# A change to a kernel

A Trainium2 kernel in raw Bass. Each change is traced through the code before it is run; then its result is given, and at the end why.

## The inputs

From the reference program:

~~~python
D_MODEL = 1024
BATCH = 1
SEQ = 256
DEPTH = 2
CHUNK = 64
BLOCK = 128
N_META = 16
PAD_FRONT = BLOCK - N_META
HEAD_DIM = 64
SB_WIDTH = D_MODEL // 2
SB_HEADS = SB_WIDTH // HEAD_DIM
RWKV_WIDTH = D_MODEL // 2
RWKV_HEADS = RWKV_WIDTH // HEAD_DIM
DECAY_RANK = max(32, round(1.8 * D_MODEL ** 0.5 / 32) * 32)
AAA_RANK = max(32, round(1.8 * D_MODEL ** 0.5 / 32) * 32)
MV_RANK = max(32, round(1.3 * D_MODEL ** 0.5 / 32) * 32)
GATE_RANK = max(32, round(0.6 * D_MODEL ** 0.8 / 32) * 32)
RWKV_COLS = 3 * RWKV_WIDTH + DECAY_RANK + AAA_RANK + GATE_RANK
RWKV_SPLITS = (RWKV_WIDTH, RWKV_WIDTH + DECAY_RANK, 2 * RWKV_WIDTH + DECAY_RANK,
               3 * RWKV_WIDTH + DECAY_RANK, 3 * RWKV_WIDTH + DECAY_RANK + AAA_RANK)
RWKV_GN_EPS = 64e-5
SWA_Q_HEADS = 8
SWA_KV_HEADS = 2
SWA_GROUPS = SWA_Q_HEADS // SWA_KV_HEADS
SWA_WIDTH = SWA_Q_HEADS * HEAD_DIM
SWA_KV_WIDTH = SWA_KV_HEADS * HEAD_DIM
WINDOW = 128
WINDOW_CHUNKS = WINDOW // CHUNK
N_BRANCH = 3
~~~

The reference program's inputs, by name, type and shape:

~~~text
x: float32 [1, 256, 1024]
meta_tokens: float32 [16, 1024]
rel_bias: float32 [32, 8]
norm_mix: float32 [2, 1024]
w_in: float32 [2, 1024, 7200]
tshift_mu: float32 [2, 1824]
rwkv_w0: float32 [2, 512]
rwkv_w2: float32 [2, 64, 512]
rwkv_a0: float32 [2, 512]
rwkv_a2: float32 [2, 64, 512]
rwkv_g2: float32 [2, 160, 512]
rwkv_k_k: float32 [2, 512]
rwkv_k_a: float32 [2, 512]
rwkv_r_k: float32 [2, 8, 64]
rwkv_ln_g: float32 [2, 512]
rwkv_ln_b: float32 [2, 512]
vres_mu: float32 [1, 1024]
vres_w1: float32 [1, 1024, 32]
vres_w2: float32 [1, 32, 512]
vres_b: float32 [1, 512]
sinks: float32 [2, 8]
w_proj_a: float32 [2, 512, 1024]
w_proj_b: float32 [2, 512, 1024]
w_proj_c: float32 [2, 512, 1024]
w_out: float32 [2, 1024, 1024]
norm_ffn: float32 [2, 1024]
dense_w_gate: float32 [1, 1024, 3584]
dense_w_up: float32 [1, 1024, 3584]
dense_w_down: float32 [1, 3584, 1024]
moe_router: float32 [1, 1024, 8]
moe_w_gate: float32 [1, 8, 1024, 3584]
moe_w_up: float32 [1, 8, 1024, 3584]
moe_w_down: float32 [1, 8, 3584, 1024]
norm_final: float32 [1024]
~~~

## The kernel

This version passes the check below. Parts that the changes do not touch are left out, as marked.

~~~python
from contextlib import ExitStack
import numpy as np
import concourse.bass as bass
from concourse import mybir
F32 = mybir.dt.float32
F32R = mybir.dt.float32r
I32 = mybir.dt.int32
U32 = mybir.dt.uint32
ALU = mybir.AluOpType
ACT = mybir.ActivationFunctionType
AX = mybir.AxisListType
P = 128
D = 1024
KT = D // P
SEQ, META = 256, 16
T = SEQ + META
DEPTH = 2
# ... lines 18 to 25 left out
FF = 3584
FG = FF // 512
NE = 8
# ... lines 29 to 33 left out
NBUCKET = 32
LINE = 336
LINE_TOP = T - 1
RING = 3
DENSE_BLOCKS = (range(0, 4), range(4, FG))
# ... lines 39 to 44 left out
for _n, _w in (("ident", P), ("ones", P), ("headones", P), ("negsuffix", P), ("negones", P), ("negmask", P),
               ("before", P), ("sbmask", 432), ("level", 6 * P), ("strict", P), ("bd", P), ("incl", CH),
               ("stack", CH), ("reset", TP), ("iota", 2 * P), ("iota8", NE), ("bucket", LINE)):
    CONST_COLS[_n] = (_at, _w)
    _at += _w
NCONST = _at
# ... lines 51 to 58 left out
NPARAM = _at
PER_LAYER = dict(
    sq_done=2, proj_done=32, proj_copied=32, z_done=8, sp_done=8, arg_done=8, at_done=8, ya_done=4,
# ... lines 62 to 66 left out
for _f in range(FG):
# ... lines 68 to 70 left out
MOE_ORDER.append(("d", FG - 1))
def weight_chunks():
    out = []
    for l in range(DEPTH):
        for name, c0, n in (("Aq", 0, 512), ("Ak", 512, 512), ("Av", 1024, 512), ("Cq", COL_CQ, 512), ("Ckv", COL_CK, 256),
# ... lines 76 to 99 left out
def build_trunk(nc, x, meta, weights, experts, router, w2, a2, g2, vw1, vw2, rel_bias, consts, params, out):
    chunks = CHUNKS
    position = {(l, n): i for i, (l, n, _) in enumerate(chunks)}
    MOE0 = len(chunks)
    split_half, first_split = {}, {0: None, 1: None, "dense": None}
    halves = 0
    for l_, name, _ in chunks:
        if name[0] in "GPOD":
            stage = "dense" if name[0] == "D" else l_
            if first_split[stage] is None:
                first_split[stage] = halves
            split_half[(l_, name)] = halves
            halves += 2
    BASE = halves
    line = nc.dram_tensor("bias_line", (NE, CH, LINE), F32, kind="Internal").ap()
    with ExitStack() as ctx:
# ... lines 116 to 118 left out
        def S(name):
            if name not in sems:
                sems[name] = ctx.enter_context(nc.semaphore(name))
            return sems[name]
        def at(name, l, i):
            assert 0 <= i < PER_LAYER[name], name
            return l * PER_LAYER[name] + i + 1
        ring = [sb(f"ring{i}", [P, 4096]) for i in range(RING)]
        hT = sb("hT", [P, KT, T])
        at_xn = -(-nc.sbuf_base // 32) * 32
        xn = sb("xn", [P, KT, T + 1])
        cst = sb("cst", [P, NCONST])
        prm = sb("prm", [P, DEPTH, NPARAM])
# ... lines 132 to 136 left out
        router_sb = sb("router_sb", [P, KT, NE])
        relb = sb("relb", [NBUCKET, NE])
        lin = sb("lin", [NE, LINE])
# ... lines 140 to 158 left out
        WH = [pinned(f"WH{i}", [P, 2048], at1 + 4 * 2048 * 2 * i) for i in range(3)]
        WL = [pinned(f"WL{i}", [P, 2048], at1 + 4 * 2048 * (2 * i + 1)) for i in range(3)]
# ... lines 161 to 168 left out
        PS = ctx.enter_context(nc.psum_tensor("PS", [P, 8, 512], F32))
        def C(name, lo=0, n=None):
            o, w = CONST_COLS[name]
            return cst[:, o + lo:o + (w if n is None else lo + n)]
        def prm_col(l, name, i):
            o, w = PARAM_COLS[name]
            return prm[:, l, o + i:o + i + 1]
# ... lines 176 to 211 left out
        N_TILES = 15
        N_UNITS = (5, 4)
        def unit_tiles(l, u):
            lo, hi = N_TILES * u // N_UNITS[l], N_TILES * (u + 1) // N_UNITS[l]
            return range(lo, lo + 2), range(lo + 2, hi)
# ... lines 217 to 221 left out
        ENGINES = ("pe", "act", "dve")
        stage_no = dict.fromkeys(ENGINES, 0)
        def end_stage(eng, who):
            stage_no[who] += 1
            eng.drain().then_inc(S(f"{who}_stage"), 1)
            for other in ENGINES:
                if other != who:
# ... lines 229 to 235 stand in the diff
        for i in range(len(chunks)):
            total[i % RING] += 32
            landed_at.append(total[i % RING])
        landed_moe0 = list(total)
# ... lines 240 to 246 stand in the diff
            return n * HALVES + (first_half[(kind, f)] + half + 1 + BASE)
        half_chunk = [name for name in split_half for _ in range(2)]
        def after_half(events, l, name, half):
            return events.setdefault(split_half[(l, name)] + half + 2, [])
        def split_stage(work, first, count, events, done=0):
            for g in range(first, first + count + 2):
                if first + done <= g < first + count:
                    work(g)
                for do, *args in events.get(g, []):
                    do(*args)
        def at_half(events, kind, f, half, later):
            events.setdefault(min(first_half[(kind, f)] + half + later, HALVES - 1), [])
            return events[min(first_half[(kind, f)] + half + later, HALVES - 1)]
# ... lines 260 to 267 stand in the diff
            if before:
                before(eng, 0)
            with eng.Fori(0, NE - 1) as e:
                body(eng, e, e, 0, False)
            body(eng, NE - 1, NE - 1, 0, True)
            with overflow_branch(eng):
                with eng.Fori(0, PASSES - 1) as again:
                    if before:
                        before(eng, again + 1)
                    with eng.Fori(0, NE - 1) as e:
                        body(eng, e, again * NE + e + NE, again + 1, False)
                    body(eng, NE - 1, again * NE + (2 * NE - 1), again + 1, True)
# ... lines 280 to 284 left out
        def _(sp):
            def bias_tables():
                sp.wait_ge(S("lin_copied"), 1)
                sp.dma_start(line, bc(lin[:, :], [NE, CH, LINE], 1)).then_inc(S("line_stored"), 16)
                sp.wait_ge(S("line_stored"), 16)
                def toeplitz(dst, head0, r0, rows, unit_step, units, n):
                    src = bass.AP(tensor=line.tensor, offset=head0 * CH * LINE + r0,
                                  ap=[[LINE - 1, rows], [unit_step * CH * LINE, units], [1, n]])
                    sp.dma_start(dst, src).then_inc(S("bias_ready"), 16)
                for j2 in range(2):
                    rows = slice(64 * j2, 64 * j2 + 64)
                    toeplitz(bias0[rows, :, :], j2, LINE_TOP - META, 64, 2, 4, 80)
                    toeplitz(biasb[rows, :, :], j2, LINE_TOP - 64, 64, 2, 4, P)
                    for c in range(1, NXC):
                        toeplitz(biasm[rows, c - 1, :, :], j2, LINE_TOP - META - 64 * c, 64, 2, 4, META)
                for j in range(4):
                    toeplitz(biasq[16 * j:16 * j + 16, :, :], j, LINE_TOP, META, 4, 2, META)
# ... lines 302 to 314 stand in the diff
                    o = CHUNK_AT[(l, name)] + half * P * 4 * width
                    src = weights[o:o + P * 4 * width].rearrange("(p n) -> p n", p=P)
                    sp.dma_start(buf[:, half * 4 * width:(half + 1) * 4 * width], src).then_inc(S(f"landed{i % RING}"), 16)
            for_all_experts(sp, expert_loads)
            for h in range(2):
                sp.wait_ge(S("out_copied"), 2 * h + 2)
                sp.dma_start(out[0, h * P:(h + 1) * P, :], ostage[:, h, :]).then_inc(S("out_stored"), 16)
            sp.wait_ge(S("out_stored"), 32)
        @block.tensor
        def _(pe):
            def chunk(l, name):
                i = position[(l, name)]
                pe.wait_ge(S(f"landed{i % RING}"), landed_at[i])
                return ring[i % RING]
            def release(ins):
                ins.then_inc(S("chunk_used"), 1)
            def k8(buf, n=512):
                return buf[:, 0:8 * n].rearrange("p (k n) -> p k n", k=8)
            def three_products(o, lh, ll, rh, rl, first, last):
                pe.matmul(o, lh, rh, start=first, stop=False, skip_group_check=True)
# ... lines 335 to 342 stand in the diff
                wh, wl = half_ready(g)
                if before:
                    before()
                for dt in range(4):
                    for i in range(4):
                        k, c = 4 * half + i, slice(i * 512 + dt * P, i * 512 + dt * P + P)
                        ins = three_products(PS[:, bank0 + dt, 0:T], wh[:, c], wl[:, c], xh(k), xl(k), k == 0, k == KT - 1)
                ins.then_inc(S("w_used"), 1)
            def rows_half(l, name, half, xh, xl, first, last, before=None, mid=None):
                g = split_half[(l, name)] + half
                wh, wl = half_ready(g)
                for d_ in range(KT):
                    if before:
                        before(d_)
                    for i in range(2):
                        k, c = 2 * half + i, slice(i * D + d_ * P, i * D + d_ * P + P)
                        ins = three_products(PS[:, d_, 0:T], wh[:, c], wl[:, c], xh(k), xl(k), first and i == 0, last and i == 1)
# ... lines 360 to 369 left out
            def column_tiles(l, name, widths, n0, first):
                buf = k8(chunk(l, name))
                c = 0
                for i, m in enumerate(widths):
                    n = n0 + i
                    if n >= 8 and first + i >= 8:
                        pe.wait_ge(S("proj_copied"), at("proj_copied", l, n - 8))
# ... lines 377 to 379 left out
                                        start=(k == 0), stop=(k == KT - 1))
                    c += m
                    ins.then_inc(S("proj_done"), 1)
                release(spare())
            pe.wait_ge(S("setup_x"), 64)
            for k in range(KT):
                pe.transpose(PS[:, k, 0:META], xin[0:META, 0, k * P:(k + 1) * P], C("ident")[0:META, 0:META])
# ... lines 387 to 395 stand in the diff
                end_stage(pe, "pe")
                column_tiles(l, "Aq", [P] * 4, 0, 0)
                column_tiles(l, "Ak", [P] * 4, 4, 4)
                buf = k8(chunk(l, "Av"))
                for t, (t0, n) in enumerate(((0, P), (P, P), (2 * P, T - 2 * P))):
                    pe.wait_ge(S("proj_copied"), at("proj_copied", l, t))
                    for k in range(KT):
# ... lines 403 to 408 stand in the diff
                        pe.wait_ge(S("at_done"), at("at_done", l, h - 2))
                    p, r, b = h // 2, 64 * (h % 2), 2 * (h % 2)
                    kh, qh = kA[:, p], qA[:, h]
                    pe.matmul(PS[:, b, 0:T], kh[:, 0:P], qh[:, 0:T], start=True, stop=False, skip_group_check=True)
                    pe.matmul(PS[:, b + 1, 0:144], kh[:, P:2 * P], qh[:, P:T], start=True, stop=False, skip_group_check=True)
                    pe.matmul(PS[:, b + 1, 144:160], kh[:, 2 * P:3 * P], qh[:, 2 * P:T], start=False, stop=False,
                              skip_group_check=True).then_inc(S("z_done"), 1)
                def window_tile(i):
# ... lines 417 to 419 left out
                    if i >= 2:
                        pe.wait_ge(S("proj_copied"), at("proj_copied", l, 11 + i - 2))
# ... lines 422 to 463 left out
                def projection_tile(t):
# ... lines 465 to 467 left out
                    if t >= 3:
                        pe.wait_ge(S("proj_copied"), at("proj_copied", l, 17 + t - 3))
# ... lines 470 to 473 left out
                    for c, m, lo in parts:
                        for k in range(KT):
                            ins = pe.matmul(PS[lo:lo + m, 5 + t % 3, 0:T], chunk_bufs[name][:, k, c:c + m], xn[:, k, 1:T + 1],
# ... lines 477 to 745 left out
            def turn_hidden(n, f):
                pe.wait_ge(S("e_h"), n * FG + (f + 1))
                for q in range(4):
                    ins = pe.transpose(PS[:, 6, q * P:(q + 1) * P], MH[:, q * P:(q + 1) * P], C("ident"))
                ins.then_inc(S("e_ht"), 1)
            def half_products(n, j):
                kind, f = MOE_ORDER[j // 2]
# ... lines 753 to 760 stand in the diff
                        k = 4 * half + i
                        x_, w_ = slice(k * SLOTS, (k + 1) * SLOTS), slice(i * 512, (i + 1) * 512)
                        ins = three_products(o, XGH[:, x_], XGL[:, x_], WH[s_][:, w_], WL[s_][:, w_], k == 0, k == KT - 1)
                else:
                    if half == 0:
                        pe.wait_ge(S("e_htl"), n * FG + (f + 1))
                    for i in range(2):
                        q = 2 * half + i
                        for hf in range(2):
                            x_, w_ = slice(q * P, (q + 1) * P), slice(i * D + hf * 512, i * D + hf * 512 + 512)
                            ins = three_products(PS[:, 4 + hf, :], HTH[f % 2][:, x_], HTL[f % 2][:, x_], WH[s_][:, w_], WL[s_][:, w_],
                                                 f == 0 and q == 0, f == FG - 1 and q == 3)
                ins.then_inc(S("w_used"), 1)
            def expert_products(pe, e, n, run, last):
                for j in range(1, HALVES):
# ... lines 776 to 785 left out
                    if (kind, f, half) == ("d", FG - 2, 0):
                        turn_hidden(n, FG - 1)
                        gather(n + run + 2)
                pe.wait_ge(S("e_xgl"), n + run + 2)
                if not last:
# ... lines 791 to 798 left out
            def first_gather(pe, run):
                gather(run * (NE + 1) + 1)
                pe.wait_ge(S("e_xgl"), run * (NE + 1) + 1)
                half_products(run * NE, 0)
            for_all_experts(pe, expert_products, first_gather)
# ... lines 804 to 810 left out
                                           C("ident"))
                    ins.then_inc(S("out_turned"), 1)
        @block.scalar
        def _(act):
            def a(ins):
                link(act, ins, "act_chain")
            n_dma = [0]
# ... lines 818 to 829 stand in the diff
                ld(wwa[64:P, :], a2[l])
                ld(wg0[:, :], g2[l, 0:P, :])
                ld(wg1[:, :], g2[l, P:P + 32, :])
            low_rank(0, load)
            load(vw1_sb[:, :, :], vw1[0].rearrange("(k p) n -> p k n", p=P))
            load(vw2_sb[:, :], vw2[0])
            load(router_sb[:, :, :], router[0].rearrange("(k p) n -> p k n", p=P))
            assert n_dma[0] == N_SETUP, n_dma
# ... lines 838 to 849 stand in the diff
                b = position[name] % RING
                if g % 2 == 0:
                    act.wait_ge(S(f"landed{b}"), landed_at[position[name]])
                if g >= 3:
                    act.wait_ge(S("w_used"), g - 2)
                act.activation(WH[g % 3][:, :], ring[b][:, 2048 * (g % 2):2048 * (g % 2) + 2048], ACT.Copy).then_inc(S("w_hi"), 1)
            def norm(l, which, fill=()):
                act.activation(SQ[:, :, :], hT[:, :, :], ACT.Square).then_inc(S("sq_done"), 1)
# ... lines 858 to 863 left out
            def copies(l, n0, dsts, scale=1.0, first=0):
                for i, dst in enumerate(dsts):
# ... lines 866 to 869 left out
                    for d_, s_ in dst(src):
                        if ins is not None:
                            a(ins)
                        ins = act.activation(d_, s_, ACT.Copy, scale=scale)
                    ins.then_inc(S("proj_copied"), 1)
            for l in range(DEPTH):
                norm(l, 0)
                end_stage(act, "act")
                copies(l, 0, [lambda s, p=p: [(qA[0:64, 2 * p, :], s[0:64]), (qA[64:P, 2 * p + 1, :], s[64:P])] for p in range(4)], QS)
                copies(l, 4, [lambda s, p=p: [(kA[:, p, 0:T], s)] for p in range(4)], 1.0, 4)
# ... lines 880 to 885 stand in the diff
                    act.wait_ge(S("z_done"), at("z_done", l, h))
                    if h >= 2:
                        act.wait_ge(S("sp_done"), at("sp_done", l, h - 2))
                    act.activation(uA[:, s, 0:T], PS[:, b, 0:T], ACT.Abs)
                    a(act.activation(uA[:, s, T:432], PS[:, b + 1, 0:160], ACT.Abs))
                    a(act.activation(uA[:, s, :], uA[:, s, :], ACT.Exp, scale=-1.0))
                    act.activation(uA[:, s, :], uA[:, s, :], ACT.Ln, bias=1.0).then_inc(S("u_done"), 1)
# ... lines 893 to 908 left out
                act.activation(vW[0:80, 0, :], PS[0:80, 6, 0:P], ACT.Copy)
                act.activation(vW[:, 1:4, :], PS[:, 6, P:4 * P].rearrange("p (a b) -> p a b", b=P), ACT.Copy).then_inc(S("c_vtc"), 1)
                def projected(t):
# ... lines 912 to 917 left out
                    act.activation(dst, PS[0:rows, 5 + t % 3, 0:T], ACT.Copy).then_inc(S("proj_copied"), 1)
                for u in range(N_UNITS[l]):
# ... lines 920 to 928 left out
                    if meta_q or u == 0:
                        rows, w = (META, P) if meta_q else (80, 512)
                        act.activation(pTC[0:rows, :, :].rearrange("p a b -> p (a b)")[:, 0:w], PS[0:rows, 2, 0:w], ACT.Copy)\
                            .then_inc(S("c_tc"), 1)
                    else:
                        act.activation(pTC[:, :, :].rearrange("p a b -> p (a b)"), PS[:, 2, :], ACT.Copy)
                        act.activation(pTm[0:META, :, :].rearrange("p a b -> p (a b)"), PS[0:META, 3, :], ACT.Copy)\
# ... lines 936 to 939 left out
                    if meta_q:
                        act.activation(yC[:, :, 0:META], PS[:, 4, 0:64].rearrange("p (a b) -> p a b", b=META), ACT.Copy).then_inc(S("c_yc"), 1)
                    else:
                        t0 = META + CH * u
                        act.activation(yC[:, :, t0:t0 + CH], PS[:, 4, 0:256].rearrange("p (a b) -> p a b", b=CH), ACT.Copy)\
# ... lines 945 to 959 left out
                act.activation(GT[:, :, PADC:TP], PS[:, 0:4, 0:T], ACT.Copy).then_inc(S("w_ev"), 1)
                if l:
                    act.wait_ge(S("v_mm"), 1)
                    act.activation(PX[0:32, 1, PADC:TP], PS[0:32, 4, 0:T], ACT.Copy).then_inc(S("v_ev"), 1)
# ... lines 964 to 970 left out
                for i in range(3):
# ... lines 972 to 974 left out
                    for n in ((0, 1, 2), (3, 4, 5), (6, 7))[i]:
                        act.wait_ge(S("eg_done"), 8 * l + n + 1)
                        act.activation(EG[:, n, :], PS[:, n % 4, 0:T], ACT.Copy).then_inc(S("eg_copied"), 1)
                end_stage(act, "act")
                for c in range(NCH):
                    cc = slice(c * CH, (c + 1) * CH)
                    def copy(name, s_, o, src, scale=1.0):
                        act.activation(o[:, 2 * s_:2 * s_ + 2, :], src.rearrange("p (a b) -> p a b", a=2), ACT.Copy, scale=scale)\
                            .then_inc(S(f"r{s_}_{name}"), 1)
                    def keys_rows(s_):
                        act.wait_ge(*W("mm", s_, l, c))
                        copy("vc", s_, Vst, PS[:, 4 * s_ + 2, 0:P])
                        act.activation(BT[:, 2 * s_:2 * s_ + 2, :], PS[:, 4 * s_ + 1, 0:256].rearrange("p (a b) -> p a b", a=2), ACT.Copy)
                        act.activation(HT[:, 2 * s_:2 * s_ + 2, :], PS[:, 4 * s_ + 1, 256:512].rearrange("p (a b) -> p a b", a=2), ACT.Copy)
# ... lines 989 to 1002 left out
                    def result(s_):
                        act.wait_ge(*W("y", s_, l, c))
                        act.activation(Y[:, 2 * s_:2 * s_ + 2, cc], PS[:, 4 * s_ + 1, 0:P].rearrange("p (a b) -> p a b", a=2), ACT.Copy)\
# ... lines 1006 to 1010 left out
                    act.activation(kr[:, :, 0, :], KK[:, :, cc], ACT.Copy)
                    act.activation(kr[:, :, 1, :], R[:, :, cc], ACT.Copy).then_inc(S("r_kr"), 1)
# ... lines 1013 to 1019 left out
                high_half(first_split[l])
                act.wait_ge(S("n_e"), at("n_e", l, 0))
                act.activation(K[:, :, PADC:TP], K[:, :, PADC:TP], ACT.Sqrt).then_inc(S("n_s"), 1)
                high_half(first_split[l] + 1)
                end_stage(act, "act")
                act.activation(YH[0][:, :, :], yA[:, :, :], ACT.Copy).then_inc(S("x_hi"), 1)
# ... lines 1026 to 1028 left out
                high_half(first_split[l] + 2)
                act.activation(XH[:, 0:4, :], xn[:, 0:4, 1:T + 1], ACT.Copy).then_inc(S("x_hi"), 1)
                act.activation(XH[:, 4:8, :], xn[:, 4:8, 1:T + 1], ACT.Copy).then_inc(S("x_hi"), 1)
                for b, y in ((1, R[:, :, PADC:TP]), (2, yC[:, :, :])):
                    act.activation(YH[b][:, :, :], y, ACT.Copy).then_inc(S("x_hi"), 1)
                def gates(b, h):
                    act.wait_ge(S("w_used"), split_half[(l, f"G{b}{h}")] + 2)
# ... lines 1036 to 1038 left out
                def merged_high(h):
                    act.wait_ge(S("m_sum"), 2 * l + h + 1)
                    act.activation(XH[:, 4 * h:4 * h + 4, :], MG[:, 4 * h:4 * h + 4, :], ACT.Copy).then_inc(S("x_hi"), 1)
# ... lines 1042 to 1047 left out
                split_stage(high_half, first_split[l], 18, events, 3)
# ... lines 1049 to 1052 left out
                norm(l, 1, [first_split["dense"] + i for i in range(3)] if l == 0 else ())
                end_stage(act, "act")
                if l == 0:
                    act.activation(FXH[:, 0:4, :], xn[:, 0:4, 1:T + 1], ACT.Copy).then_inc(S("fx_hi"), 1)
                    act.activation(FXH[:, 4:8, :], xn[:, 4:8, 1:T + 1], ACT.Copy).then_inc(S("fx_hi"), 1)
                    def silu(f):
                        act.wait_ge(S("w_used"), split_half[(0, f"DG{f}")] + 2)
# ... lines 1060 to 1062 left out
                    def hidden_high(f):
                        q = 4 * (f % 4)
                        act.wait_ge(S("f_h"), f + 1)
                        act.activation(FHH[:, q:q + 4, :], HF[:, q:q + 4, :], ACT.Copy).then_inc(S("f_hi"), 1)
                    events = {}
                    for f in range(FG):
                        after_half(events, l, f"DG{f}", 1).append((silu, f))
                        after_half(events, l, f"DU{f}", 1).append((hidden_high, f))
                    split_stage(high_half, first_split["dense"], 6 * FG, events, 3)
                    end_stage(act, "act")
            act.wait_ge(S("q_turn"), 1)
            for t in range(2):
                ins = act.activation(hnT[:, t, :].rearrange("p (a b) -> p a b", a=2), PS[:, 1 + 2 * t:3 + 2 * t, :], ACT.Copy)
# ... lines 1076 to 1079 left out
            def expert_high(n, j):
                b = (MOE0 + j // 2) % RING
                if j % 2 == 0:
                    act.wait_ge(S(f"landed{b}"), n * (32 * PER_BUF) + (landed_moe0[b] + 32 * (j // 2 // RING + 1)))
                act.wait_ge(S("w_used"), n * HALVES + (j - 2 + BASE))
                act.activation(WH[(BASE + j) % 3][:, :], ring[b][:, 2048 * (j % 2):2048 * (j % 2) + 2048], ACT.Copy).then_inc(S("w_hi"), 1)
            def gathered_high(act, wait_for):
                act.wait_ge(S("e_xg"), wait_for)
                act.activation(XGH[:, :].rearrange("p (a b) -> p a b", a=2), PS[:, 2:4, :], ACT.Copy).then_inc(S("e_xgh"), 1)
            def expert_highs(act, e, n, run, last):
# ... lines 1090 to 1092 left out
                def hidden_high(f):
                    act.wait_ge(S("e_ht"), n * FG + (f + 1))
                    act.activation(HTH[f % 2][:, :], PS[:, 6, :], ACT.Copy).then_inc(S("e_hth"), 1)
                def scatter_rows(f):
                    act.wait_ge(S("e_st"), n + 1)
                    act.activation(SELT[:, :], PS[:, 7, 0:SEQ], ACT.Copy).then_inc(S("e_stc"), 1)
                events = {}
                for f in range(FG):
                    at_half(events, "g", f, 1, 2).append((gate, f))
                    at_half(events, "u", f, 1, 5 if f < FG - 1 else 3).append((hidden_high, f))
                at_half(events, "u", 3, 1, 4).append((scatter_rows, 3))
                for j in range(3, HALVES):
# ... lines 1105 to 1107 left out
                gathered_high(act, n + run + 2)
                if not last:
                    expert_high(n + 1, 0)
                    expert_high(n + 1, 1)
                act.wait_ge(S("w_used"), used(n, "d", FG - 1))
                act.activation(YE[:, :].rearrange("p (a b) -> p a b", a=2), PS[:, 4:6, :], ACT.Copy).then_inc(S("e_y"), 1)
                if not last:
                    expert_high(n + 1, 2)
            def first_highs(act, run):
                for j in range(3):
                    expert_high(run * NE, j)
                gathered_high(act, run * (NE + 1) + 1)
            for_all_experts(act, expert_highs, first_highs)
            end_stage(act, "act")
            norm(DEPTH, 0)
            for t in range(4):
                act.wait_ge(S("out_turned"), t + 1)
                act.activation(ostage[:, t // 2, 512 * (t % 2):512 * (t % 2) + 512], PS[:, 1 + t, :], ACT.Copy).then_inc(S("out_copied"), 1)
        @block.gpsimd
        def _(pool):
# ... lines 1128 to 1138 stand in the diff
                    cc = slice(c * CH, (c + 1) * CH)
                    if c:
                        for s_ in range(2):
                            pool.wait_ge(*W("mm", s_, l, c - 1))
                    block_diagonal(Bbd, AI[:, :, cc])
                    block_diagonal(Hbd, K[:, :, cc])
                    block_diagonal(VTbd, V[:, :, cc]).then_inc(S("r_bd"), 1)
                    if c:
# ... lines 1147 to 1162 stand in the diff
                link(dve, ins, "dve_chain")
            tt = lambda o, a_, b_, op: dve.tensor_tensor(o, a_, b_, op)
# ... lines 1165 to 1175 stand in the diff
                dve.wait_ge(S("rt_done"), 2 * l + which + 1)
                v(dve.reciprocal(rstd[:, :], rstd[:, :]))
                for k in range(KT):
                    ins = dve.scalar_tensor_tensor(xn[:, k, 1:T + 1], hT[:, k, :], prm_col(min(l, DEPTH - 1), gain, k), rstd[:, :],
                                                   ALU.mult, ALU.mult)
                return ins
            for l in range(DEPTH):
# ... lines 1183 to 1188 stand in the diff
                for h in range(8):
                    s, b = h % 2, 2 * (h % 2)
                    dve.wait_ge(S("u_done"), 8 * l + h + 1)
                    if h >= 2:
                        dve.wait_ge(S("arg_done"), at("arg_done", l, h - 2))
                    dve.scalar_tensor_tensor(spA[:, s, 0:T], PS[:, b, 0:T], 0.0, uA[:, s, 0:T], ALU.max, ALU.add)
                    v(dve.scalar_tensor_tensor(spA[:, s, T:432], PS[:, b + 1, 0:160], 0.0, uA[:, s, T:432], ALU.max, ALU.add))
                    tt(spA[:, s, :], spA[:, s, :], C("sbmask"), ALU.mult).then_inc(S("sp_done"), 1)
# ... lines 1197 to 1203 left out
                for u in range(5):
# ... lines 1205 to 1224 left out
                    v(tt(mC[0:m, 0:w], mC[0:m, 0:w], prm[0:m, l, o:o + w], ALU.max))
                    tt(mC[0:m, 4:4 + w], prm[0:m, l, o:o + w], mC[0:m, 0:w], ALU.subtract)
                    tt(sv, sv, bc(mC[0:m, 0:w], [m, w, n], 2), ALU.subtract).then_inc(S("c_m"), 1)
# ... lines 1228 to 1237 left out
                def mix(X_, rows, mus, sem=None):
                    w = X_.shape[1]
                    d_ = DD[0:rows, 0:w, PADC:TP]
                    v(tt(d_, X_[0:rows, :, PADC - 1:TP - 1], X_[0:rows, :, PADC:TP], ALU.subtract))
# ... lines 1242 to 1254 left out
                else:
                    v(tt(SQ_v[:, :, :], xn[:, :, 0:T], xn[:, :, 1:T + 1], ALU.subtract))
# ... lines 1257 to 1262 left out
                if l:
                    v(tt(SV[:, :, TR], VF[:, :, TR], V[:, :, TR], ALU.subtract))
# ... lines 1265 to 1293 left out
                tt(LW[:, :, :], LWG[:, :, :], LW[:, :, :], ALU.subtract).then_inc(S("g_done"), 1)
# ... lines 1295 to 1308 left out
                for c in range(NCH):
# ... lines 1310 to 1314 left out
                    def start(s_):
# ... lines 1316 to 1318 left out
                        signal(tt(t2, bc(C("ident"), [P, 2, P], 1), t2, ALU.subtract), "tt", s_)
# ... lines 1320 to 1326 left out
                    def power(s_, w):
                        dve.wait_ge(*W("p", s_, l, c, w))
                        signal(tt(PW[:, 2 * s_:2 * s_ + 2, :], bc(C("ident"), [P, 2, P], 1),
                                  PS[:, 4 * s_ + 2, 0:256].rearrange("p (a b) -> p a b", a=2), ALU.subtract), "pw", s_)
# ... lines 1331 to 1361 left out
                def operand_low(n, lo, x_, hi):
                    dve.wait_ge(S("x_hi"), 7 * l + n)
                    tt(lo, x_, hi.bitcast(F32), ALU.subtract).then_inc(S("x_lo"), 1)
                low_half(first_split[l])
                low_half(first_split[l] + 1)
                operand_low(1, YL[0][:, :, :], yA[:, :, :], YH[0][:, :, :])
                low_half(first_split[l] + 2)
# ... lines 1369 to 1373 left out
                def gated(b, h):
# ... lines 1375 to 1377 left out
                    else:
                        dve.wait_ge(S("w_used"), split_half[(l, f"P{b}")] + 2)
# ... lines 1380 to 1386 left out
                def merged_low(h):
                    q = slice(4 * h, 4 * h + 4)
                    dve.wait_ge(S("x_hi"), 7 * l + 6 + h)
                    tt(ML[:, q, :], MG[:, q, :], XH[:, q, :].bitcast(F32), ALU.subtract).then_inc(S("x_lo"), 1)
                def residual(h):
                    q = slice(4 * h, 4 * h + 4)
                    dve.wait_ge(S("w_used"), split_half[(l, f"O{h}")] + 2)
                    v(tt(hT[:, q, :], hT[:, q, :], PS[:, q, 0:T], ALU.add))
# ... lines 1395 to 1402 left out
                split_stage(low_half, first_split[l], 18, events, 3)
# ... lines 1404 to 1406 left out
                if l == 0:
                    for i in range(2):
                        dve.wait_ge(S("fx_hi"), i + 1)
                        q = slice(4 * i, 4 * i + 4)
                        tt(XL[:, q, 1:T + 1], xn[:, q, 1:T + 1], FXH[:, q, :].bitcast(F32), ALU.subtract).then_inc(S("fx_lo"), 1)
                    def hidden(f):
                        dve.wait_ge(S("w_used"), split_half[(0, f"DU{f}")] + 2)
# ... lines 1414 to 1416 left out
                    def hidden_low(f):
                        q = 4 * (f % 4)
                        dve.wait_ge(S("f_hi"), f + 1)
                        tt(FHL[:, q:q + 4, :], HF[:, q:q + 4, :], FHH[:, q:q + 4, :].bitcast(F32), ALU.subtract).then_inc(S("f_lo"), 1)
                    def down(last, h):
                        q = slice(4 * h, 4 * h + 4)
                        dve.wait_ge(S("w_used"), split_half[(0, f"DD{last}")] + 2)
                        tt(hT[:, q, :], hT[:, q, :], PS[:, q, 0:T], ALU.add).then_inc(S("f_acc"), 1)
                    events = {}
                    for f in range(FG):
# ... lines 1427 to 1431 left out
                    split_stage(low_half, first_split["dense"], 6 * FG, events)
# ... lines 1433 to 1440 left out
            for t in range(2):
                v(tt(MR[:, 176 + t:177 + t], MR[:, 113 + 8 * t:114 + 8 * t], MR[:, 112 + 8 * t:113 + 8 * t], ALU.subtract))
# ... lines 1443 to 1464 left out
            dve.wait_ge(S("route_flag"), 1)
            end_stage(dve, "dve")
            slots = MR[:, 64:64 + 2 * (NE + 1)].rearrange("p (t e) -> p t e", t=2)
            gates = MR[:, 32:48].rearrange("p (t e) -> p t e", t=2)
            def v_e(wait_for, ins):
                ins.then_inc(S("e_chain"), 1)
                dve.wait_ge(S("e_chain"), wait_for)
# ... lines 1472 to 1479 stand in the diff
                    v_e(n * steps + (i + 1), ins)
                dve.memset(small[:, 59:60], 0.0).then_inc(S("e_free"), 1)
                link_e(0, dve.tensor_copy(MR[:, 164:166], gates[:, :, bass.ds(e, 1)]))
                link_e(1, dve.tensor_copy(MR[:, 160:162], slots[:, :, bass.ds(e, 1)]))
                for t in range(2):
                    ins = dve.tensor_scalar(SEL[:, 2 + t, :], C("iota", 0, SLOTS), MR[:, 160 + t:161 + t], MR[:, 164 + t:165 + t],
                                            ALU.is_equal, ALU.mult)
                ins.then_inc(S("e_selg"), 1)
                link_e(2, dve.tensor_copy(MR[:, 162:164], slots[:, :, bass.ds(e + 1, 1)]))
                dve.wait_ge(S("e_xg"), n + run + 1)
                select_next(S("e_sel"))
                def hidden(f):
                    dve.wait_ge(S("w_used"), used(n, "u", f))
                    dve.wait_ge(S("e_s"), n * FG + (f + 1))
                    tt(MH[:, :], MS[:, :], PS[:, 2 * (f % 2) + 1, :], ALU.mult).then_inc(S("e_h"), 1)
                def hidden_low(f):
                    dve.wait_ge(S("e_hth"), n * FG + (f + 1))
                    tt(HTL[f % 2][:, :], PS[:, 6, :], HTH[f % 2][:, :].bitcast(F32), ALU.subtract).then_inc(S("e_htl"), 1)
                events = {}
                for f in range(FG):
                    at_half(events, "u", f, 1, 2).append((hidden, f))
                    at_half(events, "u", f, 1, 5 if f < FG - 1 else 3).append((hidden_low, f))
                for j in range(3, HALVES):
# ... lines 1503 to 1505 left out
                gathered_low(n + run + 2)
                if not last:
# ... lines 1508 to 1511 left out
                for i, b in enumerate((2, 6)):
                    o = halves(hT[:, 4 * i:4 * i + 4, META:T])
                    ins = tt(o, o, PS[:, b:b + 2, :].rearrange("p a (b n) -> p a b n", b=2), ALU.add)
                link_e(3, ins)
            def gathered_low(wait_for):
                dve.wait_ge(S("e_xgh"), wait_for)
                tt(XGL[:, :].rearrange("p (a b) -> p a b", a=2), PS[:, 2:4, :], XGH[:, :].bitcast(F32).rearrange("p (a b) -> p a b", a=2),
                   ALU.subtract).then_inc(S("e_xgl"), 1)
# ... lines 1520 to 1523 left out
            def first_select(dve, run):
                if not (isinstance(run, int) and run == 0):
                    ins = dve.tensor_scalar(slots, slots, -float(SLOTS), None, ALU.add)
                    ins.then_inc(S("p_chain"), 1)
                    dve.wait_ge(S("p_chain"), run * 2)
                dve.tensor_copy(MR[:, 162:164], slots[:, :, 0]).then_inc(S("p_chain"), 1)
                dve.wait_ge(S("p_chain"), run * 2 + 1)
                select_next(S("e_sel"))
                for j in range(3):
                    expert_low(run * NE, j)
                gathered_low(run * (NE + 1) + 1)
            for_all_experts(dve, expert_hidden, first_select)
# ... lines 1536 to 1538 left out
def constant_array():
    c = np.zeros((P, NCONST), np.float32)
# ... lines 1541 to 1571 left out
    put("iota8", np.tile(np.arange(NE)[None], (P, 1)))
    n = np.maximum(LINE_TOP - np.arange(LINE), 0)
    large = 16 + (np.log(np.maximum(n, 1).astype(np.float32) / np.float32(16)) / np.float32(np.log(8.0)) * np.float32(16)).astype(np.int32)
    bucket = np.where(n < 16, n, np.minimum(large, NBUCKET - 1))
    put("bucket", np.arange(NBUCKET)[:, None] == bucket[None])
# ... lines 1577 to 1634 left out
def expert_array(a):
    gate, up = [a[n][0].reshape(NE, 2, 4, P, FG, 512).transpose(0, 4, 1, 3, 2, 5).reshape(NE, FG, 2, P, 2048)
                for n in ("moe_w_gate", "moe_w_up")]
    down = a["moe_w_down"][0].reshape(NE, FG, 2, 2, P, D).transpose(0, 1, 2, 4, 3, 5).reshape(NE, FG, 2, P, 2048)
    out = np.empty((NE, len(MOE_ORDER), 2, P, 2048), np.float32)
    for i, (kind, f) in enumerate(MOE_ORDER):
        out[:, i] = {"g": gate, "u": up, "d": down}[kind][:, f]
    return out.reshape(NE, 2 * len(MOE_ORDER), P, 2048)
_PLAIN = ["x", "meta_tokens"]
_PLAIN_SMALL = ["moe_router", "rwkv_w2", "rwkv_a2", "rwkv_g2", "vres_w1", "vres_w2", "rel_bias"]
def kernel(**inputs):
# ... lines 1646 to 1653 left out
    given += [("consts", constant_array()), ("params", parameter_array(a))]
# ... lines 1655 to 1661 left out
~~~

## The check

Each version is built for the chip and then run in the instruction-level simulator with its race detector on. The run must end, and the outputs must be finite and agree with the reference within bounds. A version can fail by a data race, a semaphore race, a deadlock, NaN or inf, wrong values, a read of memory that it has not written, or a refusal by the build. The simulator fills memory that was never written with NaN and refuses most reads of bytes that still belong to an earlier tile.

## Change 1, to the kernel above

~~~diff
--- before.py
+++ after.py
@@ -229,7 +229,7 @@
                     eng.wait_ge(S(f"{other}_stage"), stage_no[who])
         def bc(v, shape, axis):
             return v.unsqueeze(axis).broadcast_to(shape)
-        N_SETUP = 10
+        N_SETUP = 9
         block = ctx.enter_context(nc.Block())
         landed_at = []
         total = [0] * RING
@@ -240,7 +240,6 @@
         assert len(MOE_ORDER) % RING == 0
         PER_BUF = len(MOE_ORDER) // RING
         HALVES = 2 * len(MOE_ORDER)
-        POOL_COLS = 640
         assert HALVES % 3 == 0
         first_half = {key: 2 * i for i, key in enumerate(MOE_ORDER)}
         def used(n, kind, f, half=1):
@@ -260,8 +259,7 @@
         def expert_loads(sp, e, n, run, last):
             for i in range(len(MOE_ORDER)):
                 b = (MOE0 + i) % RING
-                for lo in ("w_lo_dve", "w_lo_pool"):
-                    sp.wait_ge(S(lo), n * HALVES + (2 * i - 2 * RING + 2 + BASE))
+                sp.wait_ge(S("w_lo"), n * HALVES + (2 * i - 2 * RING + 2 + BASE))
                 for half in range(2):
                     sp.dma_start(ring[b][:, 2048 * half:2048 * half + 2048], experts[e, 2 * i + half, :, :]).then_inc(S(f"landed{b}"), 16)
         def for_all_experts(eng, body, before=None):
@@ -302,13 +300,12 @@
             sp.wait_ge(S("setup_x"), 64)
             for i, (l, name, width) in enumerate(chunks):
                 buf = ring[i % RING]
-                if i == RING:
+                if i == RING + 2:
                     bias_tables()
                 if i >= RING:
                     last = chunks[i - RING][:2]
                     if last in split_half:
-                        for lo in ("w_lo_dve", "w_lo_pool"):
-                            sp.wait_ge(S(lo), split_half[last] + 2)
+                        sp.wait_ge(S("w_lo"), split_half[last] + 2)
                     else:
                         sp.wait_ge(S("chunk_used"), sum(c[:2] not in split_half for c in chunks[:i - RING + 1]))
                 for half in range(2):
@@ -335,8 +332,7 @@
                 pe.matmul(o, ll, rh, start=False, stop=False, skip_group_check=True)
                 return pe.matmul(o, lh, rl, start=False, stop=last, skip_group_check=True)
             def half_ready(g):
-                pe.wait_ge(S("w_lo_dve"), g + 1)
-                pe.wait_ge(S("w_lo_pool"), g + 1)
+                pe.wait_ge(S("w_lo"), g + 1)
                 return WH[g % 3], WL[g % 3]
             def columns_half(l, name, half, bank0, xh, xl, before=None):
                 g = split_half[(l, name)] + half
@@ -387,9 +383,6 @@
                 for t in range(2):
                     ins = pe.transpose(PS[:, k, META + t * P:META + (t + 1) * P], xin[:, 1 + t, k * P:(k + 1) * P], C("ident"))
                 ins.then_inc(S("in_turned"), 1)
-            pe.wait_ge(S("setup"), 16 * N_SETUP)
-            pe.wait_ge(S("in_copied"), 1)
-            pe.matmul(PS[0:NE, 0, 0:LINE], relb[:, :], C("bucket")[0:NBUCKET, :], start=True, stop=True).then_inc(S("line_done"), 1)
             end_stage(pe, "pe")
             for l in range(DEPTH):
                 norm(l, 0)
@@ -403,6 +396,10 @@
                         ins = pe.matmul(PS[0:n, t, :], xn[:, k, 1 + t0:1 + t0 + n], buf[:, k, :], start=(k == 0), stop=(k == KT - 1))
                     ins.then_inc(S("proj_done"), 1)
                 release(spare())
+                if l == 0:
+                    pe.wait_ge(S("setup"), 16 * N_SETUP)
+                    pe.wait_ge(S("proj_copied"), at("proj_copied", l, 7))
+                    pe.matmul(PS[0:NE, 7, 0:LINE], relb[:, :], C("bucket")[0:NBUCKET, :], start=True, stop=True).then_inc(S("line_done"), 1)
                 end_stage(pe, "pe")
                 def zscores(h):
                     if h >= 2:
@@ -753,8 +750,7 @@
                 half, s_ = j % 2, (BASE + j) % 3
                 if (kind, f, half) == ("g", 1, 0):
                     pe.wait_ge(S("e_free"), n + 1)
-                pe.wait_ge(S("w_lo_dve"), n * HALVES + (j + 1 + BASE))
-                pe.wait_ge(S("w_lo_pool"), n * HALVES + (j + 1 + BASE))
+                pe.wait_ge(S("w_lo"), n * HALVES + (j + 1 + BASE))
                 if kind in "gu":
                     o = PS[:, 2 * (f % 2) + (kind == "u"), :]
                     for i in range(4):
@@ -818,12 +814,12 @@
             def load(dst, src):
                 act.dma_start(dst, src).then_inc(S("setup"), 16)
                 n_dma[0] += 1
-            act.dma_start(cst[:, 0:P], consts[:, 0:P]).then_inc(S("setup_x"), 16)
+            act.dma_start(cst[:, 0:2 * P], consts[:, 0:2 * P]).then_inc(S("setup_x"), 16)
             act.dma_start(xin[0:META, 0, :], meta).then_inc(S("setup_x"), 16)
             for t in range(2):
                 act.dma_start(xin[:, 1 + t, :], x[0, t * P:(t + 1) * P, :]).then_inc(S("setup_x"), 16)
-            load(cst[:, P:NCONST], consts[:, P:NCONST])
-            load(prm[:, :, :], params.rearrange("l p n -> p l n"))
+            act.dma_start(prm[:, :, :], params.rearrange("l p n -> p l n")).then_inc(S("setup_p"), 16)
+            load(cst[:, 2 * P:NCONST], consts[:, 2 * P:NCONST])
             load(relb[:, :], rel_bias)
             def low_rank(l, ld):
                 ld(wwa[0:64, :], w2[l])
@@ -838,12 +834,7 @@
             act.wait_ge(S("setup_x"), 64)
             for k in range(KT):
                 act.wait_ge(S("in_turned"), k + 1)
-                ins = act.activation(hT[:, k, :], PS[:, k, 0:T], ACT.Copy)
-                if k == 0:
-                    ins.then_inc(S("in_copied"), 1)
-            act.wait_ge(S("line_done"), 1)
-            act.activation(lin[:, :], PS[0:NE, 0, 0:LINE], ACT.Copy).then_inc(S("lin_copied"), 1)
-            act.wait_ge(S("setup"), 16 * N_SETUP)
+                act.activation(hT[:, k, :], PS[:, k, 0:T], ACT.Copy)
             end_stage(act, "act")
             def high_half(g):
                 name = half_chunk[g]
@@ -880,6 +871,10 @@
                 for t, n in enumerate((P, P, T - 2 * P)):
                     act.wait_ge(S("proj_done"), at("proj_done", l, 8 + t))
                     act.activation(vA[0:n, t, :], PS[0:n, t, :], ACT.Copy).then_inc(S("proj_copied"), 1)
+                if l == 0:
+                    act.wait_ge(S("setup"), 16 * N_SETUP)
+                    act.wait_ge(S("line_done"), 1)
+                    act.activation(lin[:, :], PS[0:NE, 7, 0:LINE], ACT.Copy).then_inc(S("lin_copied"), 1)
                 end_stage(act, "act")
                 def soft(h):
                     s, b = h % 2, 2 * (h % 2)
@@ -1128,11 +1123,6 @@
             mask4 = bc(C("bd").rearrange("p (a b) -> p a b", a=2), [P, 4, 2, CH], 1)
             def block_diagonal(o, src):
                 return pool.tensor_tensor(o[:, :, :].rearrange("p a (b c) -> p a b c", b=2), bc(src, [P, 4, 2, CH], 2), mask4, ALU.mult)
-            c0 = 2048 - POOL_COLS
-            def low_half(g):
-                pool.wait_ge(S("w_hi"), g + 1)
-                pool.tensor_tensor(WL[g % 3][:, c0:2048], ring[position[half_chunk[g]] % RING][:, 2048 * (g % 2) + c0:2048 * (g % 2) + 2048],
-                                   WH[g % 3][:, c0:2048].bitcast(F32), ALU.subtract).then_inc(S("w_lo_pool"), 1)
             for l in range(DEPTH):
                 pool.wait_ge(S("r_open"), at("r_open", l, 0))
                 for c in range(NCH):
@@ -1147,16 +1137,6 @@
                         for s_ in range(2):
                             pool.wait_ge(*W("x", s_, l, c - 1))
                     block_diagonal(Kbd, KK[:, :, cc]).then_inc(S("r_kbd"), 1)
-                split_stage(low_half, first_split[l], 18, {})
-                if l == 0:
-                    split_stage(low_half, first_split["dense"], 6 * FG, {})
-            def expert_lows(pool, e, n, run, last):
-                for j in range(HALVES):
-                    i, half = j // 2, j % 2
-                    pool.wait_ge(S("w_hi"), n * HALVES + (j + 1 + BASE))
-                    pool.tensor_tensor(WL[(BASE + j) % 3][:, c0:2048], ring[(MOE0 + i) % RING][:, 2048 * half + c0:2048 * half + 2048],
-                                       WH[(BASE + j) % 3][:, c0:2048].bitcast(F32), ALU.subtract).then_inc(S("w_lo_pool"), 1)
-            for_all_experts(pool, expert_lows)
         @block.vector
         def _(dve):
             def v(ins):
@@ -1165,11 +1145,10 @@
             dve.memset(xn[:, :, 0:1], 0.0)
             v(dve.memset(egc[:, :, :], 0.0))
             end_stage(dve, "dve")
-            lows = 2048 - POOL_COLS
             def low_half(g):
                 dve.wait_ge(S("w_hi"), g + 1)
-                tt(WL[g % 3][:, 0:lows], ring[position[half_chunk[g]] % RING][:, 2048 * (g % 2):2048 * (g % 2) + lows],
-                   WH[g % 3][:, 0:lows].bitcast(F32), ALU.subtract).then_inc(S("w_lo_dve"), 1)
+                tt(WL[g % 3][:, :], ring[position[half_chunk[g]] % RING][:, 2048 * (g % 2):2048 * (g % 2) + 2048],
+                   WH[g % 3][:, :].bitcast(F32), ALU.subtract).then_inc(S("w_lo"), 1)
             def norm(l, which, gain):
                 dve.wait_ge(S("sum_done"), 2 * l + which + 1)
                 dve.tensor_scalar(rstd[:, :], PS[:, 0, 0:T], 1.0 / D, EPS, ALU.mult, ALU.add).then_inc(S("ms_done"), 1)
@@ -1183,6 +1162,8 @@
                 dve.memset(kA[:, :, T:384], 0.0)
                 dve.memset(qA[:, :, :], 0.0)
                 dve.memset(vA[:, 2, :], 0.0)
+                if l == 0:
+                    dve.wait_ge(S("setup_p"), 16)
                 v(norm(l, 0, "norm_mix"))
                 end_stage(dve, "dve")
                 end_stage(dve, "dve")
@@ -1472,8 +1453,8 @@
             def expert_low(n, j):
                 half = j % 2
                 dve.wait_ge(S("w_hi"), n * HALVES + (j + 1 + BASE))
-                tt(WL[(BASE + j) % 3][:, 0:lows], ring[(MOE0 + j // 2) % RING][:, 2048 * half:2048 * half + lows],
-                   WH[(BASE + j) % 3][:, 0:lows].bitcast(F32), ALU.subtract).then_inc(S("w_lo_dve"), 1)
+                tt(WL[(BASE + j) % 3][:, :], ring[(MOE0 + j // 2) % RING][:, 2048 * half:2048 * half + 2048],
+                   WH[(BASE + j) % 3][:, :].bitcast(F32), ALU.subtract).then_inc(S("w_lo"), 1)
             def expert_hidden(dve, e, n, run, last):
                 steps = 4
                 def link_e(i, ins):
~~~

### Trace

1. The hunks in order.
   - `N_SETUP` goes from 10 to 9; semaphore `setup`.
   - `POOL_COLS` is removed.
   - `expert_loads` waits on `w_lo` instead of two semaphores.
   - SP: `bias_tables()` moves from `i == RING` to `i == RING + 2`, and split-chunk reuse waits on `w_lo`.
   - PE `half_ready` waits on `w_lo`.
   - PE: the bias-line matmul (bank 0) leaves the setup; it returns after `Av` for `l == 0`, in bank 7, with a `setup` wait and a `proj_copied` wait.
   - PE `half_products` waits on `w_lo`.
   - ACT: the `setup_x` load of `cst` widens to columns 0 to 2P; `prm` goes to `setup_p`; the rest of `cst` starts at 2P.
   - ACT: `in_copied`, the early `lin` copy and the early `setup` wait go; a `setup` wait and the `lin` copy from bank 7 follow the `vA` copies.
   - Pool: both low-half routines and its expert loop go.
   - DVE: `low_half` and `expert_low` cover all 2048 columns and increment `w_lo`; a `setup_p` wait precedes the first `norm`.

2. Setup counts. The `load` calls left are `cst[:, 2P:NCONST]`, `relb`, four in `low_rank`, `vw1_sb`, `vw2_sb`, `router_sb`: 1+1+4+3 = 9. The assert `n_dma[0] == N_SETUP` holds and `setup` ends at 144. `setup_x` still has four DMAs (cst, meta, two x tiles), so 64 is the full count. `setup_p` has one DMA and a wait for 16. The Trainium skill's DMA page says only the full 16 per DMA means all data landed; each wait asks for the sum of everything on its semaphore, so none can be met early.

3. Which data lost its early guard? ACT formerly waited `setup` before its first `end_stage`, and PE before its own, which covered every setup load for all three engines. Now stage 1 runs with only `setup_x` known, and the first norm with only `setup_x` and, on DVE, `setup_p`.
   - PE transposes read `C("ident")`, columns 0 to P. The table lists `("ident", P), ("ones", P)` first, and the old code loaded `cst[:, 0:P]` for ident, so ident starts at 0 and ones occupies P to 2P, inside the widened load.
   - PE's `norm` body is left out; `sum_done`, and DVE's reading of `PS[:, 0, 0:T]` in every partition, fit an all-ones product over `SQ`. PE passed `pe.wait_ge(S("setup_x"), 64)` before it.
   - DVE's `norm` reads `prm_col(...)`, and `dve.wait_ge(S("setup_p"), 16)` stands before it.

   Part of ACT's norm (lines 858 to 863) is unprinted; its visible line reads only `hT`.

4. Later readers of `prm` and `cst`. DVE reads `C("sbmask")` only after two `end_stage` calls following the norm. The second waits for `act_stage` and `pe_stage` at the end of the A stage, and both engines have by then executed `wait_ge(S("setup"), 16 * N_SETUP)`. `prm` readers on other engines come after DVE's `end_stage` following the norm, which comes after the `setup_p` wait. Stage A on ACT uses immediate scales (`QS`, 1.0), not `prm`. Pool's `C("bd")` is read after `r_open` of layer 0, deep in later stages. `wwa`, `wg0`, `vw1_sb` and `router_sb` belong to later products, behind PE's own wait.

5. The line matmul's operands: `relb[:, :]` and `C("bucket")[0:NBUCKET, :]`. Both are in `setup`, and PE waits 144 directly above. The output `PS[0:NE, 7, 0:LINE]` is 8 partitions by 336 fp32, 1344 bytes, inside one 2 KiB bank. `start=True` clears written bits only for bank 7's first quadrant, where no group is open: tiles `Aq`, `Ak` ended with `stop=(k == KT - 1)`.

6. Bank 7 ownership. `column_tiles(l, "Ak", [P] * 4, 4, 4)` gives tile numbers 4 to 7; tile 7 is the only plausible stage A user of bank 7, and the exact bank expression is left out. ACT copies tiles 0 to 7 with one `proj_copied` increment each, in FIFO order. `at("proj_copied", 0, 7)` is 0 + 7 + 1 = 8, so all eight column tiles are evacuated when PE goes on. The `Av` tiles sit in banks 0, 1, 2 and their copies never touch bank 7. Could increments 9 to 11 from `vA` satisfy the wait in place of the eighth? They follow it on ACT's strict FIFO, so no.

7. ACT's copy waits `line_done` 1, reads bank 7 and writes `lin`, then `end_stage(act)` drains. PE's next bank 7 write is behind its own `end_stage`, which waits `act_stage`. `spare()` is not printed, but its last call precedes the line matmul on PE and its next follows the barrier. No collision on bank 7.

8. Removal of `in_copied`: it guarded only bank 0 against the line matmul while ACT copied `hT` out. The next bank 0 write is the norm, after `end_stage(pe)` has waited for ACT's drain. It closes.

9. Deadlock question on SP. Chunks begin Aq 0, Ak 1, Av 2, Cq 3, Ckv 4.
   - i=3 waits `chunk_used` 1, released after Aq; i=4 waits 2, after Ak.
   - i=5 runs `bias_tables()`, which waits `lin_copied` 1. That needs ACT after `vA`, which needs `line_done`, which needs PE after Av (chunk 2, loaded at i=2) plus `setup` and `proj_copied` 8. None needs chunk 5 or the bias tables.

   PE's matmul precedes its `end_stage`, and ACT's copy precedes ACT's, so no barrier sits inside the chain. After `lin_copied` SP stores `line`, waits `line_stored` 16, issues the reads and then waits `chunk_used` 3, already released after Av.

10. Does the later bias write hit live bytes? The destinations are `bias0`, `biasb`, `biasm`, `biasq`. In the passing order they had to stay intact from an earlier landing to their use, so no other writer can intervene in that span. Their count on `bias_ready` is unchanged; the waiting lines are left out.

11. Low halves, layer path. DVE calls `low_half(first_split[l])`, +1, +2, then `split_stage(..., 18, events, 3)`, which does g = first+3 to first+17: 18 increments. Dense has no `done`: 42. Total 18+42+18 = 78 = `BASE`. For g=0 PE waits 1; middle g=40 waits 41; last g=77 waits 78. Increments come from DVE alone and in order.

12. Full-width write hazards. DVE waits `w_hi` g+1; ACT issued that high copy after `w_used` g-2 for g >= 3, so PE finished half g-3 in the same `WL[g % 3]`. PE reads `WH`/`WL` only after `w_lo` g+1. SP reuses a ring buffer at `w_lo >= split_half[last] + 2`; ACT's high reads are before that through `w_hi`. Columns 1408 to 2048 were formerly Pool's. Could they alias scan buffers that Pool alone protected? Pool's block diagonals signal `r_bd` and `r_kbd` toward the scan, and Pool took no part in the stage barrier, so its own queue order was the only thing special to it. The pinned layout and lines 1013 to 1019 are left out, but the first 1408 columns of the same tiles were written by DVE at the same point.

13. Experts. DVE did columns 0 to `lows` for every half: `first_select` does j = 0 to 2 and the loop `range(3, HALVES)`, with the `not last` branch preparing the next expert's (lines left out). Wait values keep the form `n * HALVES + (j + 1 + BASE)`. SP at n=0, i=0 waits BASE - 4 = 74, at n=0, i=20 waits 78 + 36 = 114; both are reached from the preceding halves. DVE's place in program order is as before, only longer, so no cycle enters. Dropping Pool's loop removes a consumer and its semaphore, and no printed wait still names `w_lo_pool` or `in_copied`.

14. Legality: `tensor_tensor` on DVE with two full-partition SBUF inputs starts both in quadrant 0, so the Vector page's cross-quadrant hang does not apply. The ring is [P, 4096], and the slice 2048·(g%2) + 2048 ends at 4096 at most.

15. Weighing: no fault found. The riskiest access is the line matmul in bank 7; `pe.wait_ge(S("proj_copied"), at("proj_copied", l, 7))` closes its start and the stage barrier its end. The next is the unguarded first norm, closed by the widened `setup_x` load and `setup_p`. What remains uncertain lies in unprinted lines such as the norm bodies. The forecast is that the version passes.

Verdict before the run: it passes the check (chance of passing: 90 in 100).

### Result

The version passed the check. It also gave the right result on a Trainium2 chip.

## Why change 1 passed

A near version deadlocked:

~~~text
DeadlockException: Deadlock detected!
simulate(): machine quiescent with 9 timeline(s) still parked — deadlock:
  The program has branches, so an instruction said to be still to come may never run.
  Core 0: SP is stuck at I-284 (EventSemaphore, just before kernel.py:265): w_lo_dve (Sem109) is 0 and must be >= 74. Nothing found on this core adds to it.
  Core 0: PL is stuck at I-15913 (EventSemaphore, just after kernel.py:1126): barrier_Pool_Activation_PE_DVE_SP_gather (Sem96) is 0 and must be >= 4. SP I-15910 (Drain, just after kernel.py:319) would add 1, but comes 395 instructions after I-284, where SP is stuck; 3 more instructions would add to it.
[cut]
~~~

From that version to this one (the hunks that bear on the fault; 8 others are left out):

~~~diff
--- before.py
+++ after.py
@@ -260,6 +260,5 @@
             for i in range(len(MOE_ORDER)):
                 b = (MOE0 + i) % RING
-                for lo in ("w_lo_dve", "w_lo_pool"):
-                    sp.wait_ge(S(lo), n * HALVES + (2 * i - 2 * RING + 2 + BASE))
+                sp.wait_ge(S("w_lo"), n * HALVES + (2 * i - 2 * RING + 2 + BASE))
                 for half in range(2):
                     sp.dma_start(ring[b][:, 2048 * half:2048 * half + 2048], experts[e, 2 * i + half, :, :]).then_inc(S(f"landed{b}"), 16)
~~~

The easiest break was the rename from two low-half semaphores to one. DVE's `low_half` and `expert_low` now increment only `w_lo`, so every waiter must use that name: `half_ready`, `half_products`, SP's chunk reuse and SP's `expert_loads`. The line that keeps it right in the last is `sp.wait_ge(S("w_lo"), n * HALVES + (2 * i - 2 * RING + 2 + BASE))`.

The near version still waited there on `w_lo_dve` and `w_lo_pool`. Its message says SP is stuck at I-284: `w_lo_dve (Sem109) is 0 and must be >= 74`, and "Nothing found on this core adds to it". With n = 0, i = 0, RING = 3 and BASE = 78 the wait is 0 - 6 + 2 + 78 = 74, the first expert load. Pool's parked barrier follows from SP.

Here BASE = 18 + 42 + 18 = 78 increments of `w_lo` come from the trunk, so 74 is met before any expert half.

The moved line matmul is also ordered, by `at("proj_copied", l, 7)` = 8 and ACT's wait on `line_done`. The rule, that a wait needs a producer under the same name, comes from the code and the message.

The trace in hindsight. The forecast was right. Steps 11 and 13 decided it: 78 trunk increments, and SP waits of 74 at i = 0 and 114 at i = 20, recount correctly. Step 13 lists `w_lo_pool` and `in_copied` as gone but not `w_lo_dve`, the name in the near version's message; step 1 records that wait as moved to `w_lo`. Step 15 ranks bank 7 as riskiest, and the near version failed elsewhere.



Steps 3, 6, 8, 10, 12 and 13 lean on left-out lines: the norm bodies, the `column_tiles` bank, the `bias_ready` waits, the pinned layout and the next-expert calls. The pass settles these for the simulator; the stated correct chip run supports the same result there.

To carry over. When two semaphores are merged into one, check every wait on the old names, including those in loop bodies such as `expert_loads`, and recount the first threshold against the increments left under the new name.
